# FFN RMSNorm statistics kept as token rows on four partition quadrants, with reworked sum and spread matmuls

A Trainium2 kernel in raw Bass, reviewed for correctness before it was run.

## The reference

~~~python
import jax, jax.numpy as jnp
from jax import lax
import numpy as np
D_MODEL = 1024
BATCH = 1
SEQ = 512
DEPTH = 2
CHUNK = 64
D_FF = 2816
SSD_WIDTH = D_MODEL // 2
SSD_HEAD_DIM = 64
SSD_HEADS = SSD_WIDTH // SSD_HEAD_DIM
SSD_GROUPS = 2
SSD_STATE = 64
SSD_CONV = 4
SSD_CONV_DIM = SSD_WIDTH + 2 * SSD_GROUPS * SSD_STATE
HG_WIDTH = D_MODEL - SSD_WIDTH
HG_HEADS = 8
HG_VAL_HEAD = HG_WIDTH // HG_HEADS
HG_KEY_HEAD = 64
HG_KEY_DIM = HG_HEADS * HG_KEY_HEAD
HG_CHUNK = 16
D_MIX = SSD_WIDTH + HG_WIDTH
D_PROJ = SSD_WIDTH + SSD_CONV_DIM + SSD_HEADS + 2 * HG_KEY_DIM + 2 * HG_WIDTH
NORM_EPS = 1e-6
kernel_name = "hymba_ssd_hgrn2_macaron_trunk"
def rmsnorm(x, w):
    xf = x.astype(jnp.float32)
    xf = xf * lax.rsqrt(jnp.mean(xf * xf, axis=-1, keepdims=True) + NORM_EPS)
    return (xf * w.astype(jnp.float32)).astype(x.dtype)
def swiglu(h, w_gate, w_up, w_down):
    return (jax.nn.silu(h @ w_gate) * (h @ w_up)) @ w_down
def chunk_state_scan(decay, contrib):
    decay_t = jnp.moveaxis(decay, 1, 0)
    contrib_t = jnp.moveaxis(contrib, 1, 0)
    def step(state, inp):
        d, c = inp
        return d * state + c, state
    _, prev = lax.scan(step, jnp.zeros_like(contrib_t[0]), (decay_t, contrib_t))
    return jnp.moveaxis(prev, 0, 1)
def causal_depthwise_conv(u, w, b):
    L = u.shape[1]
    upad = jnp.pad(u, ((0, 0), (SSD_CONV - 1, 0), (0, 0)))
    out = sum(upad[:, k:k + L] * w[k] for k in range(SSD_CONV))
    return out + b
def ssd_mixer(z, xbc_raw, dt_raw, conv_w, conv_b, dt_bias, a_log, d_skip, norm_w):
    Bsz, L, _ = z.shape
    nc = L // CHUNK
    R = SSD_HEADS // SSD_GROUPS
    xbc = jax.nn.silu(causal_depthwise_conv(xbc_raw, conv_w, conv_b))
    xs, Bm, Cm = jnp.split(xbc, [SSD_WIDTH, SSD_WIDTH + SSD_GROUPS * SSD_STATE], axis=-1)
    dt = jax.nn.softplus(dt_raw + dt_bias)
    A = -jnp.exp(a_log).reshape(SSD_GROUPS, R)
    xs = xs.reshape(Bsz, nc, CHUNK, SSD_GROUPS, R, SSD_HEAD_DIM)
    Bm = Bm.reshape(Bsz, nc, CHUNK, SSD_GROUPS, SSD_STATE)
    Cm = Cm.reshape(Bsz, nc, CHUNK, SSD_GROUPS, SSD_STATE)
    dt = dt.reshape(Bsz, nc, CHUNK, SSD_GROUPS, R)
    x_dt = xs * dt[..., None]
    a_cum = jnp.cumsum(dt * A, axis=2)
    causal = jnp.tril(jnp.ones((CHUNK, CHUNK), dtype=bool))[None, None, :, :, None, None]
    seg = a_cum[:, :, :, None] - a_cum[:, :, None, :]
    decay_ts = jnp.where(causal, jnp.exp(jnp.where(causal, seg, 0.0)), 0.0)
    cb = jnp.einsum('bctgn,bcsgn->bctsg', Cm, Bm)
    y_intra = jnp.einsum('bctsg,bctsgr,bcsgrp->bctgrp', cb, decay_ts, x_dt)
    decay_end = jnp.exp(a_cum[:, :, -1:] - a_cum)
    contrib = jnp.einsum('bcsgn,bcsgr,bcsgrp->bcgrpn', Bm, decay_end, x_dt)
    chunk_decay = jnp.exp(a_cum[:, :, -1])[..., None, None]
    s_prev = chunk_state_scan(chunk_decay, contrib)
    y_inter = jnp.einsum('bctgn,bcgrpn,bctgr->bctgrp', Cm, s_prev, jnp.exp(a_cum))
    y = y_intra + y_inter + d_skip.reshape(SSD_GROUPS, R)[:, :, None] * xs
    y = y.reshape(Bsz, L, SSD_WIDTH) * jax.nn.silu(z)
    yg = y.reshape(Bsz, L, SSD_GROUPS, SSD_WIDTH // SSD_GROUPS)
    yg = yg * lax.rsqrt(jnp.mean(yg * yg, axis=-1, keepdims=True) + NORM_EPS)
    return yg.reshape(Bsz, L, SSD_WIDTH) * norm_w
def hgrn2_mixer(q_raw, f_raw, i_raw, g_raw, lb, norm_w):
    Bsz, L, _ = q_raw.shape
    nc = L // HG_CHUNK
    kshp = (Bsz, nc, HG_CHUNK, HG_HEADS, HG_KEY_HEAD)
    lbh = lb.reshape(HG_HEADS, HG_KEY_HEAD)
    a = f_raw.reshape(kshp)
    q = jax.nn.silu(q_raw).reshape(kshp)
    f = lbh + (1.0 - lbh) * jax.nn.sigmoid(a)
    logf = jnp.log(f)
    k = (1.0 - lbh) * jax.nn.sigmoid(-a)
    v = i_raw.reshape(Bsz, nc, HG_CHUNK, HG_HEADS, HG_VAL_HEAD)
    b = jnp.cumsum(logf, axis=2)
    b_last = b[:, :, -1:]
    b_ref = b[:, :, HG_CHUNK // 2 - 1:HG_CHUNK // 2]
    qe_rel = q * jnp.exp(b - b_ref)
    ke_rel = k * jnp.exp(b_ref - b)
    kd = k * jnp.exp(b_last - b)
    mask = jnp.tril(jnp.ones((HG_CHUNK, HG_CHUNK), dtype=bool))
    scores = jnp.einsum('bcthd,bcshd->bchts', qe_rel, ke_rel)
    scores = jnp.where(mask, scores, 0.0)
    o_intra = jnp.einsum('bchts,bcshv->bcthv', scores, v)
    contrib = jnp.einsum('bcshd,bcshv->bchdv', kd, v)
    decay = jnp.exp(b_last[:, :, 0])[..., None]
    s_prev = chunk_state_scan(decay, contrib)
    o_inter = jnp.einsum('bcthd,bchdv->bcthv', q * jnp.exp(b), s_prev)
    o = (o_intra + o_inter).reshape(Bsz, L, HG_HEADS, HG_VAL_HEAD)
    o = o * lax.rsqrt(jnp.mean(o * o, axis=-1, keepdims=True) + NORM_EPS) * norm_w
    o = o * jax.nn.silu(g_raw.reshape(Bsz, L, HG_HEADS, HG_VAL_HEAD))
    return o.reshape(Bsz, L, HG_WIDTH)
def setup_inputs(seed: int = 0) -> dict:
    key = jax.random.key(seed)
    ks = jax.random.split(key, 24)
    f32 = jnp.float32
    def nrm(k, shape, fan_in):
        return jax.random.normal(k, shape, f32) * (fan_in ** -0.5)
    def gain(k, shape):
        return 1.0 + 0.05 * jax.random.normal(k, shape, f32)
    u = jax.random.uniform(ks[11], (DEPTH, SSD_HEADS), f32)
    dt0 = jnp.exp(u * (jnp.log(0.1) - jnp.log(0.001)) + jnp.log(0.001))
    dt_bias = dt0 + jnp.log(-jnp.expm1(-dt0))
    return {
        "x": jax.random.normal(ks[0], (BATCH, SEQ, D_MODEL), f32),
        "ffn1_norm": gain(ks[1], (DEPTH, D_MODEL)),
        "ffn1_w_gate": nrm(ks[2], (DEPTH, D_MODEL, D_FF), D_MODEL),
        "ffn1_w_up": nrm(ks[3], (DEPTH, D_MODEL, D_FF), D_MODEL),
        "ffn1_w_down": nrm(ks[4], (DEPTH, D_FF, D_MODEL), D_FF),
        "mix_norm": gain(ks[5], (DEPTH, D_MODEL)),
        "w_in": nrm(ks[6], (DEPTH, D_MODEL, D_PROJ), D_MODEL),
        "ssd_conv_w": nrm(ks[7], (DEPTH, SSD_CONV, SSD_CONV_DIM), SSD_CONV),
        "ssd_conv_b": 0.02 * jax.random.normal(ks[8], (DEPTH, SSD_CONV_DIM), f32),
        "ssd_dt_bias": dt_bias,
        "ssd_a_log": jnp.log(jax.random.uniform(ks[9], (DEPTH, SSD_HEADS), f32, 1.0, 16.0)),
        "ssd_d": gain(ks[10], (DEPTH, SSD_HEADS)),
        "ssd_norm_w": gain(ks[12], (DEPTH, SSD_WIDTH)),
        "hg_lb_logits": 0.5 * jax.random.normal(ks[13], (DEPTH, HG_KEY_DIM), f32),
        "hg_norm_w": gain(ks[14], (DEPTH, HG_VAL_HEAD)),
        "w_out": nrm(ks[15], (DEPTH, D_MIX, D_MODEL), D_MIX),
        "ffn2_norm": gain(ks[16], (DEPTH, D_MODEL)),
        "ffn2_w_gate": nrm(ks[17], (DEPTH, D_MODEL, D_FF), D_MODEL),
        "ffn2_w_up": nrm(ks[18], (DEPTH, D_MODEL, D_FF), D_MODEL),
        "ffn2_w_down": nrm(ks[19], (DEPTH, D_FF, D_MODEL), D_FF),
        "final_norm": gain(ks[20], (D_MODEL,)),
    }
def reference(x, ffn1_norm, ffn1_w_gate, ffn1_w_up, ffn1_w_down, mix_norm, w_in,
              ssd_conv_w, ssd_conv_b, ssd_dt_bias, ssd_a_log, ssd_d, ssd_norm_w,
              hg_lb_logits, hg_norm_w, w_out, ffn2_norm, ffn2_w_gate, ffn2_w_up,
              ffn2_w_down, final_norm):
    f32 = jnp.float32
    lb_p = jax.nn.softmax(hg_lb_logits.astype(f32), axis=0)
    lower_bounds = jnp.cumsum(lb_p, axis=0) - lb_p[0]
    split_idx = list(np.cumsum([SSD_WIDTH, SSD_CONV_DIM, SSD_HEADS,
                                HG_KEY_DIM, HG_KEY_DIM, HG_WIDTH])[:])
    for l in range(DEPTH):
        x = x + 0.5 * swiglu(rmsnorm(x, ffn1_norm[l]), ffn1_w_gate[l], ffn1_w_up[l], ffn1_w_down[l])
        h = rmsnorm(x, mix_norm[l])
        proj = (h @ w_in[l]).astype(f32)
        z, xbc, dt_raw, q_raw, f_raw, i_raw, g_raw = jnp.split(proj, split_idx, axis=-1)
        y_ssd = ssd_mixer(z, xbc, dt_raw, ssd_conv_w[l].astype(f32), ssd_conv_b[l].astype(f32),
                          ssd_dt_bias[l].astype(f32), ssd_a_log[l].astype(f32),
                          ssd_d[l].astype(f32), ssd_norm_w[l].astype(f32))
        y_hg = hgrn2_mixer(q_raw, f_raw, i_raw, g_raw, lower_bounds[l], hg_norm_w[l].astype(f32))
        y = jnp.concatenate([y_ssd, y_hg], axis=-1).astype(x.dtype)
        x = x + y @ w_out[l]
        x = x + 0.5 * swiglu(rmsnorm(x, ffn2_norm[l]), ffn2_w_gate[l], ffn2_w_up[l], ffn2_w_down[l])
    return rmsnorm(x, final_norm)
_drawn_inputs = setup_inputs
def setup_inputs(seed=0):
    import zlib
    import numpy as np
    out = dict(_drawn_inputs(seed))
    spreads = {}
    factors = {'ssd_conv_b': 2.851}
    for name, (base, spread) in spreads.items():
        noise = np.random.default_rng([zlib.crc32(name.encode()), seed]).standard_normal(out[name].shape)
        drawn = base * np.exp(spread * noise) if base else spread * noise
        out[name] = __import__('jax').numpy.asarray(drawn.astype(out[name].dtype))
    for name, factor in factors.items():
        out[name] = (out[name] * factor).astype(out[name].dtype)
    return out
~~~

## The kernel before

This version passed the check below.

Parts that the change does not touch are left out, as marked.

~~~python
import numpy as np
import concourse.bass as bass
from concourse import mybir
from concourse.alu_op_type import AluOpType as ALU
from contextlib import ExitStack
F32 = mybir.dt.float32
F32R = mybir.dt.float32r
I32 = mybir.dt.int32
ACT = mybir.ActivationFunctionType
AX = mybir.AxisListType
P = 128
DEPTH = 2
T = 512
TC = T // P
D = 1024
KD = D // P
FF = 2816
NJ = FF // P
SSD_W = 512
GN = 128
NP = 4
HALF = 64
CH = 16
CT = P // CH
CREF = CH // 2 - 1
EPS = 1e-6
BIG = 8e37
MAGIC = float(0x5F3759DF - 2 ** 22 - 2 ** 30)
NS = 4
BW = KD * P
UP_BLOCKS = 2 * NJ
DN_PIECES = [(0, 8), (8, 15), (15, 22)]
DN_BLOCKS = KD * len(DN_PIECES)
PROJ = ([("f", 0), ("f", 1), ("f", 2), ("f", 3), ("q", 0)]
# ... lines 35 to 37 left out
NPROJ = len(PROJ)
AT = {kp: n for n, kp in enumerate(PROJ)}
TURNS = [None, AT["B", 0], AT["C", 0], AT["g", 0]]
SCORES = [AT["q", 1], AT["q", 2], AT["q", 3], AT["xs", 0]]
OUTS = [AT["B", 0], AT["C", 0], AT["g", 0], AT["z", 0]]
VALUES_AFTER = 4
VALUES = 4
PBLOCKS = []
# ... lines 46 to 53 left out
MIX_ROWS = NPROJ + VALUES
# ... lines 55 to 57 left out
W = FFN2 + UP_BLOCKS + DN_BLOCKS
assert W % NS == 0 and MIX0 % NS == 0 and FFN2 % NS == 0
LAST_BLOCK = {n: MIX0 + i for i, (n, _, _) in enumerate(PBLOCKS)}
VALUES0 = MIX0 + PBLOCKS.index((-1, 0, 2))
assert VALUES0 + VALUES - 1 == LAST_BLOCK[-1]
WN = 0
CW = WN + 3 * KD
CB = CW + 6 * 4
SN = CB + 6
DC = SN + NP
HN = DC + NP
DTB = HN + 1
NEGA = DTB + 8
NIN = NEGA + 8
LB = NIN
OLB = LB + NP
NCOL = OLB + NP
CONV_B, CONV_C = 4, 5
LW = BW // 2
OUT_PIECES = [(half, c) for half in range(2) for c in range(TC)]
OUT_BANKS = (0, 1, 2, 3, 4, 5, 7, 6)
OUT_FRONT, OUT_BACK = (1, 2, 5, 7), (3, 4, 6, 8)
TANHS = ([("q", 0), ("q", 1), ("cv", "B"), ("q", 2), ("cv", "C"), ("q", 3), ("g", 0)]
         + [x for p in range(NP) for x in (("cv", p), ("z", p))] + [("g", 1), ("g", 2), ("g", 3)])
DVE_STEPS = 163
CONVS = ["B", "C", 0, 1, 2, 3]
# ... lines 84 to 88 left out
class Steps:
    def __init__(self, eng, sem):
        self.eng, self.sem, self.base, self.n = eng, sem, 0, 0
    def did(self, ins):
        ins.then_inc(self.sem, 1)
        self.n += 1
    def settle(self):
        self.eng.wait_ge(self.sem, self.base + self.n)
def trunk_kernel(nc, x_cols, cols, first_norm, logits, lead, up1, dn1, mix, dt_in, up2, dn2, out):
    ctx = ExitStack()
    with ctx:
        def sb(name, shape, dt=F32, at=ctx):
            return at.enter_context(nc.sbuf_tensor(name, shape, dt))
        def ev(name, per=0, before=0, credit=0):
            return Event(ctx.enter_context(nc.semaphore(name)), per, before, credit)
# ... lines 104 to 118 left out
        ROW = 4 * T
# ... lines 120 to 126 left out
        REGION = S0 + 62 * 1024
# ... lines 128 to 204 left out
        ps = ctx.enter_context(nc.psum_tensor("ps", [P, 8, T], F32))
# ... lines 206 to 211 left out
        DOWN, NORM = 4, 6
        MIXED = (4, 5, 1, 2, 4, 5, 7, 6)
# ... lines 214 to 246 left out
        dve_step = ctx.enter_context(nc.semaphore("dve_step"))
# ... lines 248 to 373 left out
        def _(pool):
            def made(ins, n):
                ins.then_inc(consts.sem, 1)
                pool.wait_ge(consts.sem, n)
            made(pool.memset(ident[:], 0.0), 1)
# ... lines 379 to 408 left out
        def _(act):
# ... lines 410 to 413 left out
            def squares(l, k):
                act.wait_ge(x_sum.sem, x_sum.upto(l, k - 1))
                act.activation(sq[:], x[:, k % KD, :], ACT.Square).then_inc(x_sq.sem, 1)
            def residual(l, k, gain, sum_first=False):
# ... lines 418 to 442 left out
            with act.Fori(0, DEPTH) as l:
# ... lines 444 to 659 left out
                ffn(1, FFN2, 2 * KD, WN + 2 * KD)
            act.wait_ge(norm_sum.sem, norm_sum.upto(DEPTH, 0))
            act.activation(rt[:], bank(NORM)[:, 0:TC], ACT.Ln, scale=1.0 / D, bias=first[:, 0:1])\
               .then_inc(last_log.sem, 1)
            act.wait_ge(last_log.sem, 1)
            act.activation(rt[:], rt[:], ACT.Exp, scale=-0.5).then_inc(last_exp.sem, 1)
            act.wait_ge(norm_rms.sem, norm_rms.upto(DEPTH, 0))
            for c in range(TC):
                act.wait_ge(out_turned.sem, OUT_FRONT[c])
                act.activation(stage[:, c, 0:T], bank(OUT_BANKS[c]), ACT.Copy,
                               scale=rt[:, c:c + 1]).then_inc(out_act.sem, 1)
        @block.vector
        def _(dve):
            own = Steps(dve, dve_step)
            did, settle = own.did, own.settle
            tt, ts, stt = dve.tensor_tensor, dve.tensor_scalar, dve.scalar_tensor_tensor
            def rsqrt(e, rms, bk, at, n, scale):
                src, minus_half, tmp = (bank(bk)[:, at + i * n:at + i * n + n] for i in range(3))
                did(ts(minus_half, src, -0.5 * scale, -0.5 * EPS, ALU.mult, ALU.add))
                settle()
                did(ts(rms[:].bitcast(I32), minus_half.bitcast(I32), -0.5, MAGIC, ALU.mult, ALU.add))
                for step in range(3):
                    settle()
                    did(tt(tmp, minus_half, rms[:], ALU.mult))
                    settle()
                    did(tt(tmp, tmp, rms[:], ALU.mult))
                    settle()
                    ins = stt(rms[:], tmp, 1.5, rms[:], ALU.add, ALU.mult)
                    if step < 2:
                        did(ins)
                    else:
                        ins.then_inc(e.sem, 1)
            def residual(l, k, gain, update, sum_first=False):
                update(k % KD).then_inc(x_tile.sem, 1)
                if sum_first:
                    sum_of_squares(l, k)
                low_part(l, k, gain)
                if not sum_first:
                    sum_of_squares(l, k)
            def low_part(l, k, gain):
                m = k % KD
                dve.wait_ge(x_high.sem, x_high.upto(l, k))
                stt(hlo[:, m, :], x[:, m, :], gain, hhi[:, m, :].bitcast(F32), ALU.mult, ALU.subtract)\
                    .then_inc(x_low.sem, 1)
            def sum_of_squares(l, k):
                m = k % KD
                dve.wait_ge(x_sq.sem, x_sq.upto(l, k))
                if m == 0:
                    dve.tensor_copy(acc[:], sq[:]).then_inc(x_sum.sem, 1)
                else:
                    dve.wait_ge(x_sum.sem, x_sum.upto(l, k - 1))
                    tt(acc[:], acc[:], sq[:], ALU.add).then_inc(x_sum.sem, 1)
            def norm(l, ph):
                dve.wait_ge(norm_sum.sem, norm_sum.upto(l, ph))
                rsqrt(norm_rms, rt, NORM, 0, TC, 1.0 / D)
            def norm_copy(l, ph):
                dve.wait_ge(norm_spread.sem, norm_spread.upto(l, ph))
                did(dve.tensor_copy(r[:], bank(NORM)))
            for e, n in ((g_out, 2), (u_out, 2), (proj_out, 3), (x_tile, 2), (tanh_used, 2)):
                for _ in range(n):
                    dve.sem_inc(e.sem, 1)
            dve.wait_ge(consts.sem, 10)
            did(tt(pick2[:], ident[0:40, 0:8], ident[0:40, 32:40], ALU.add))
            did(tt(sel[:], ident[:, 0:8], ident[:, 32:40], ALU.add))
            for i in (64, 96):
                settle()
                did(tt(sel[:], sel[:], ident[:, i:i + 8], ALU.add))
            def lead_low(m):
                q, part = m % NS, slice(m // NS * LW, m // NS * LW + LW)
                dve.wait_ge(high.sem if m >= NS else lead_high.sem, q + 1)
                tt(wlo[:, q, part], raw[:, q, part], whi[:, q, part].bitcast(F32), ALU.subtract)\
                    .then_inc(lead_split.sem, 1)
            def first_sum(m):
                dve.wait_ge(x_sq.sem, m + 1)
                if m == 1:
                    tt(acc[:], sq8[:, 0, :], sq8[:, 1, :], ALU.add).then_inc(x_sum.sem, 1)
                elif m:
                    dve.wait_ge(x_sum.sem, m)
                    tt(acc[:], acc[:], sq8[:, m, :], ALU.add).then_inc(x_sum.sem, 1)
            dve.sem_inc(x_sum.sem, 1)
            for m in range(KD):
                low_part(0, m - KD, first[:, m:m + 1])
                lead_low(m)
                if m == 1:
                    dve.wait_ge(loaded.sem, 32)
                    did(tt(lt[:, 0, :], lg[:, 0, :], lg[:, 1, :], ALU.max))
                    settle()
                    tt(lg[:], lg[:], lt[:, 0:1, :].to_broadcast([P, DEPTH, NP]), ALU.subtract)\
                        .then_inc(lg_max.sem, 1)
                if m >= NS:
# ... lines 750 to 752 left out
            with dve.Fori(0, DEPTH) as l:
# ... lines 754 to 759 left out
                def ready(e, k=0):
                    dve.wait_ge(e.sem, e.upto(l, k))
                def made(e, ins):
                    ins.then_inc(e.sem, 1)
                def alone():
                    settle()
                    did(dve.memset(spare[:], 0.0))
                def col(c):
                    return par[:, c:c + 1]
                def gate_bounds():
                    did(ts(par[:, CW:SN], par[:, CW:SN], 0.5, None, ALU.mult))
                    did(ts(par[:, NEGA:NEGA + 8], par[:, NEGA:NEGA + 8], -1.0, None, ALU.mult))
                    did(tt(lt[:, 0, :], lg[:, 0, :], lg[:, 1, :], ALU.add))
                    settle()
                    did(dve.reciprocal(lt[:, 1, :], lt[:, 0, :]))
                    settle()
                    did(tt(lp[:], lg[:], lt[:, 1:2, :].to_broadcast([P, DEPTH, NP]), ALU.mult))
                    settle()
                    did(tt(lt[:, 2, :], lp[:, 0, :], lp[:, 1, :], ALU.add))
                    did(tt(par_all[:, 0, LB:LB + NP], lp[:, 0, :], lp[:, 0, :], ALU.subtract))
                    settle()
                    did(tt(par_all[:, 1, LB:LB + NP], lt[:, 2, :], lp[:, 0, :], ALU.subtract))
                    settle()
                    did(dve.tensor_copy(par[:, LB:LB + NP], par_all[:, l, LB:LB + NP]))
                    did(ts(par[:, OLB:OLB + NP], par_all[:, l, LB:LB + NP], -1.0, 1.0, ALU.mult, ALU.add))
                def ffn(c, wb, k0, gain0):
                    norm(l, 2 * c)
                    norm_copy(l, 2 * c)
                    alone()
                    with dve.Fori(0, NJ // 2) as i:
                        for jj in range(2):
                            k = NJ * c + jj
                            dve.wait_ge(blk.sem, blk.upto(l, wb + 2 * jj) + NS * i)
                            made(g_out, tt(g2[:, jj, :], bank(jj), r[:], ALU.mult))
                            dve.wait_ge(blk.sem, blk.upto(l, wb + 2 * jj + 1) + NS * i)
                            made(u_out, tt(u2[:, jj, :], bank(2 + jj), r[:], ALU.mult))
                            dve.wait_ge(u_out.sem, u_out.upto(l, k) + 2 * i)
                            dve.wait_ge(silu_g.sem, silu_g.upto(l, k) + 2 * i)
                            made(hid, tt(u2[:, jj, :], g2[:, jj, :], u2[:, jj, :], ALU.mult))
                            dve.wait_ge(hid_high.sem, hid_high.upto(l, k) + 2 * i)
                            made(hid_low, tt(alo[:, 2 * i + jj, :], u2[:, jj, :],
                                             ahi[:, 2 * i + jj, :].bitcast(F32), ALU.subtract))
                    if c == 0:
                        gate_bounds()
                    else:
                        did(dve.memset(first[:, 0:1], EPS))
                        settle()
                        for m in range(KD):
                            ins = ts(gain_diag(m), ident[:], col(gain0 + m), None, ALU.mult)
                            if m < KD - 1:
                                did(ins)
                            else:
                                made(diag, ins)
                    for m in range(KD):
                        def down(m):
                            ready(blk, wb + UP_BLOCKS + 3 * m + 2)
                            return stt(x[:, m, :], bank(DOWN + m % 2), 0.5, x[:, m, :], ALU.mult, ALU.add)
                        residual(l, k0 + m, col(gain0 + m), down, c == 1 and m == KD - 1)
                ffn(0, 0, 0, WN)
# ... lines 819 to 821 left out
                dve.wait_ge(dtw_in.sem, dtw_in.upto(l, 15))
                made(dt_w, tt(wg[:, :, 0:8], dtw[:], par[:, WN:WN + KD].unsqueeze(2).to_broadcast([P, KD, 8]),
                              ALU.mult))
                norm(l, 1)
                def evac(n):
                    kind, p = PROJ[n]
# ... lines 828 to 833 left out
                    else:
                        before = [t for t in TANHS[:TANHS.index((kind, p))] if t[0] != "cv"]
                        if before:
                            ready(tanh_used, TANHS.index(before[-1]))
                        made(proj_out, stt(g2[:, 0, :], src, 0.5, r[:], ALU.mult, ALU.mult))
                def silu(kind, half, dst, e=None):
                    i = TANHS.index(kind)
                    ready(tanh, i)
                    made(tanh_used, stt(dst, th[:, i % 2, :], 1.0, half, ALU.add, ALU.mult))
                def gate_bound(p):
                    ready(f_exp, p)
                    made(f_gate, ts(km[:, p, :], km[:, p, :], BIG, None, ALU.min))
                def log_gate(p):
                    ready(f_log, p)
                    did(tt(b[:, p, :], b[:, p, :], vt[:, p, :], ALU.subtract))
                    settle()
                    made(f_sum, dve.tensor_tensor_scan(b[:, p, :], keep16[:], b[:, p, :], 0.0,
                                                       ALU.mult, ALU.add))
                def gate_key(p):
                    ready(f_inv, p)
                    did(tt(km[:, p, :], km[:, p, :], inv[p][:], ALU.mult))
                def each_tile(ap):
                    return ap.unsqueeze(1).to_broadcast([P, TC, 8])
                def in_heads(a):
                    return bank(3)[:, a * TC * 8:(a + 1) * TC * 8].rearrange("p (c h) -> p c h", c=TC)
                def dt_first():
                    ready(dt_tokens)
                    did(tt(dts[:, 0], in_heads(0), rt[:].unsqueeze(2).to_broadcast([P, TC, 8]), ALU.mult))
                    settle()
                    did(tt(dts[:, 0], dts[:, 0], each_tile(par[:, DTB:DTB + 8]), ALU.add))
                    settle()
                    made(dt_abs, stt(wend[:], dts[:, 0], -1.0, dts[:, 0], ALU.mult, ALU.min))
# ... lines 866 to 957 left out
                def hg_mask(p):
                    if p >= 2:
                        ready(o_done, p - 2)
                    for h in range(2):
                        ready(score, 2 * p + h)
                        alone()
                        made(score_masked, dve.copy_predicated(
                            in_tiles(sm[:, p % 2, h, :]),
                            causal[:].bitcast(I32).unsqueeze(1).to_broadcast([P, TC, P]),
                            in_tiles(bank(5 + h))))
                def hg_states(p):
                    ready(contrib, p)
                    did(dve.tensor_copy(hs[:, 0, :], bank(3)[:, 0:HALF]))
                    for c in range(1, TC - 1):
                        settle()
                        ins = stt(hs[:, c, :], hs[:, c - 1, :], dtile[:, TC * p + c:TC * p + c + 1],
                                  bank(3)[:, HALF * c:HALF * c + HALF], ALU.mult, ALU.add)
                        if c < TC - 2:
                            did(ins)
                        else:
                            made(state, ins)
                def cb_mask():
                    for g in range(2):
                        ready(cb, g)
                        made(cb_masked, tt(cbm[:, g], in_tiles(bank(5 + g)),
                                           causal[:].unsqueeze(1).to_broadcast([P, TC, P]), ALU.mult))
                def by_head(ap, p):
                    return ap[:, :, 2 * p:2 * p + 2].unsqueeze(3).to_broadcast([P, TC, 2, HALF])
                def ends():
                    ready(last_sums)
# ... lines 988 to 1002 left out
                def ssd_main(p):
                    g = p // 2
                    gg = slice(HALF * g, HALF * g + HALF)
                    for h in range(2):
                        ready(sums_exp, 2 * p + h)
# ... lines 1008 to 1011 left out
                def ssd_states(p):
                    g = p // 2
                    gg = slice(HALF * g, HALF * g + HALF)
                    ready(s_contrib, p)
                    did(dve.tensor_copy(st[gg, 1, :], bank(6)[gg, 0:P]))
                    for c in range(2, TC):
                        for h in range(2):
                            hh = slice(HALF * h, HALF * h + HALF)
                            if h == 0:
                                settle()
                            ins = stt(st[gg, c, hh], st[gg, c - 1, hh], eh[gg, h, c * P - P + P - 1:c * P - P + P],
                                      bank(6)[gg, (c - 1) * P + HALF * h:(c - 1) * P + HALF * h + HALF],
                                      ALU.mult, ALU.add)
                            if c == TC - 1 and h == 1:
                                made(s_state, ins)
                            else:
                                did(ins)
                def ssd_gate(p):
                    ready(y_done, p)
                    if p == 3:
                        ready(ssd_low, 0)
                    did(stt(y2[:, p % 3, :], xs[:, p % 2, :], col(DC + p), bank(7), ALU.mult, ALU.add))
                    settle()
                    made(y_gated, tt(y2[:, p % 3, :], y2[:, p % 3, :], zs[:, p % 2, :], ALU.mult))
                def group_add(g):
                    ready(y_sq, 2 * g + 1)
                    made(y_added, tt(sqb[:], sqb[:], sq[:], ALU.add))
                def group_rsqrt(g):
                    ready(group_sum, g)
                    rsqrt(group_norm, rg, 6, GROUP0, TC, 1.0 / (SSD_W // 2))
                def ssd_norm(p):
                    ready(group_spread, p // 2)
                    made(ssd_y, stt(y2[:, p % 3, :], y2[:, p % 3, :], col(SN + p), bank(7), ALU.mult, ALU.mult))
                def ssd_lo(p):
                    ready(ssd_high, p)
                    made(ssd_low, tt(slo[:, p, :], y2[:, p % 3, :], shi[:, p, :].bitcast(F32), ALU.subtract))
                def head_parts():
                    by_head = rh[:].rearrange("p (c h) -> p c h", c=TC)
                    did(dve.memset(rhl[:].bitcast(F32).rearrange("p c m -> p (c m)"), 0.0))
                    did(dve.tensor_copy(hpick[:], pick2[:].bitcast(F32).unsqueeze(2).to_broadcast([40, 2 * NP, HALF])))
                    settle()
                    ready(head_norm)
                    did(dve.tensor_copy(rhl[:, :, 0:8], by_head))
                    settle()
                    made(head_split, tt(rhl[:, :, 32:40], by_head, rhl[:, :, 0:8].bitcast(F32), ALU.subtract))
                def hg_norm(p, bk):
                    ready(head_spread, p)
                    made(head_used, stt(b[:, p, :], b[:, p, :], col(HN), bank(bk), ALU.mult, ALU.mult))
                    ready(head_used, p)
                def hg_gate(p):
# ... lines 1062 to 1073 left out
                did(dve.memset(df[1][:, :, 0], 0.0))
                did(ts(first8[:], keep16[:, 0:2 * NP * TC * CT:2], -1.0, 1.0, ALU.mult, ALU.add))
                did(ts(first4[:], keep16[:, 0:4 * NP * TC * CT // 2:4], -1.0, 1.0, ALU.mult, ALU.add))
                norm_copy(l, 1)
                settle()
                for n, (kind, pr) in enumerate(PROJ):
# ... lines 1080 to 1141 left out
                            hg_norm(0, 3)
                            hg_gate(0)
                            hg_lo(0)
                        if pr == 3:
                            hg_norm(1, 3)
                    if kind == "z":
                        ready(proj_out, n)
                        if pr == 0:
                            end_weights()
                        if pr == 3:
                            group_rsqrt(0)
                        ssd_inputs(pr)
                        silu(("z", pr), g2[:, 0, :], zs[:, pr % 2, :])
                        if pr:
                            ssd_gate(pr - 1)
                        ssd_main(pr)
                        if pr == 0:
                            ready(head_sum)
                            rsqrt(head_norm, rh, 7, 0, TC * 8, 1.0 / HALF)
                            head_parts()
                    if n == AT["g", 1]:
                        ssd_states(3)
                        ready(proj_out, n)
                        silu(("g", 1), g2[:, 0, :], gs[:, 1, :])
                        hg_gate(1)
                        ssd_norm(0)
                        ssd_norm(1)
                        hg_norm(2, 3)
                        hg_norm(3, 4)
                        hg_lo(1)
                    if n == AT["g", 2]:
                        ready(proj_out, n)
                        silu(("g", 2), g2[:, 0, :], gs[:, 0, :])
                        ssd_lo(0)
                        ssd_lo(1)
                        ssd_gate(3)
                        hg_gate(2)
# ... lines 1179 to 1188 left out
                for m in range(KD):
                    def mixed(m):
                        ready(blk, OUT0 + m)
                        return stt(x[:, m, :], bank(MIXED[m]), 1.0, x[:, m, :], ALU.mult, ALU.add)
                    residual(l, KD + m, col(WN + KD + m), mixed)
                ffn(1, FFN2, 2 * KD, WN + 2 * KD)
                assert own.n == DVE_STEPS, own.n
            own.base, own.n = ahead + DEPTH * DVE_STEPS, 0
            dve.wait_ge(last_log.sem, 1)
            minus_half, tmp = (bank(NORM)[:, i * TC:i * TC + TC] for i in (1, 2))
            did(ts(minus_half, bank(NORM)[:, 0:TC], -0.5 / D, -0.5 * EPS, ALU.mult, ALU.add))
            dve.wait_ge(last_exp.sem, 1)
            settle()
            did(tt(tmp, minus_half, rt[:], ALU.mult))
            settle()
            did(tt(tmp, tmp, rt[:], ALU.mult))
            settle()
            stt(rt[:], tmp, 1.5, rt[:], ALU.add, ALU.mult).then_inc(norm_rms.sem, 1)
            dve.wait_ge(norm_rms.sem, norm_rms.upto(DEPTH, 0))
            for c in range(TC):
                dve.wait_ge(out_turned.sem, OUT_BACK[c])
                dve.tensor_scalar(stage[:, c, T:2 * T], bank(OUT_BANKS[TC + c]), rt[:, c:c + 1], None,
                                  ALU.mult).then_inc(out_dve.sem, 1)
        @block.tensor
        def _(pe):
            mm = pe.matmul
            pe.wait_ge(consts.sem, 10)
            def products(dst, q, piece, moving, start, stop):
                s = slice(piece * P, piece * P + P)
                mh, ml = moving
                mm(dst, whi[:, q, s], mh, start=start, stop=False)
                mm(dst, whi[:, q, s], ml, start=False, stop=False)
                return mm(dst, wlo[:, q, s], mh, start=False, stop=stop)
            def norm_products(l, ph):
                pe.wait_ge(x_sum.sem, x_sum.upto(l, KD * ph - 1))
                for c in range(TC):
                    last = mm(bank(NORM)[:, c:c + 1], acc[:, c * P:(c + 1) * P], ones[:, 0:1],
                              start=True, stop=True)
                last.then_inc(norm_sum.sem, 1)
            def spread(e, dst, rms):
                for c in range(TC):
                    last = mm(dst[:, c * P:(c + 1) * P], rms[:, c:c + 1].to_broadcast([P, P]), ident[:],
                              start=True, stop=True)
                last.then_inc(e.sem, 1)
            def norm_spreads(l, ph):
                pe.wait_ge(norm_rms.sem, norm_rms.upto(l, ph))
                spread(norm_spread, bank(NORM), rt)
            def h_tile(k):
                return hhi[:, k, :], hlo[:, k, :]
            with pe.Fori(0, DEPTH) as l:
                def ready(e, k=0):
                    pe.wait_ge(e.sem, e.upto(l, k))
                def norm_steps(ph, n, k):
                    if n == 0 and k in (0, KD - 1):
                        ready(x_low, KD * ph - KD + (KD - 2 if k == 0 else KD - 1))
                    if (n, k) == (0, 5):
                        norm_products(l, ph)
                    if (n, k) == (1, 3):
                        norm_spreads(l, ph)
                def ffn(c, wb):
                    ph = 2 * c
                    def begin(i, q):
                        jj, kind = q // 2, q % 2
                        free = (g_out, u_out)[kind]
                        pe.wait_ge(free.sem, free.upto(l, NJ * c + jj - 2) + 2 * i)
                        pe.wait_ge(split.sem, split.upto(l, wb + q) + NS * i)
                    def begin_lead(q):
                        jj, kind = q // 2, q % 2
                        free = (g_out, u_out)[kind]
                        pe.wait_ge(free.sem, free.upto(l, NJ * c + jj - 2))
                        pe.wait_ge(lead_split.sem, q + 1)
                        pe.wait_ge(split.sem, l * (W + q + 1) + 1)
                    def tile_products(q, k):
                        return products(bank(2 * (q % 2) + q // 2), q, k, h_tile(k), k == 0, k == KD - 1)
                    def up_staggered():
                        for step in range(KD + NS - 1):
                            for q in range(NS):
                                k = step - q
                                if k == 0:
                                    if c == 0:
                                        begin_lead(q)
                                    else:
                                        begin(0, q)
                                        if q in (1, 2):
                                            ready(x_tile, KD + MIXED.index(3 - q))
                                if c == 0 and k == KD // 2:
                                    ready(split, wb + q)
                                if q == 0 and k < KD:
                                    ready(x_low, KD * ph - KD + k)
                                if 0 <= k < KD:
                                    last = tile_products(q, k)
                                if k == KD - 1:
                                    last.then_inc(blk.sem, 1)
                            if step == KD - 2:
                                norm_products(l, ph)
                            if step == KD:
                                norm_spreads(l, ph)
                    def up(i):
                        for q in range(NS):
                            begin(i, q)
                            for k in range(KD):
                                last = tile_products(q, k)
                            last.then_inc(blk.sem, 1)
                    up_staggered()
                    written_out = 3 if c == 0 else 0
                    for i in range(1, 1 + written_out):
                        up(i)
                    with pe.Fori(1 + written_out, NJ // 2) as i:
                        up(i)
                    with pe.Fori(0, 2) as i:
                        for mm4 in range(4):
                            pe.wait_ge(x_tile.sem, x_tile.upto(l, KD * ph + mm4 - 2) + 4 * i)
                            for s, (j0, j1) in enumerate(DN_PIECES):
                                w = wb + UP_BLOCKS + 3 * mm4 + s
                                ready(hid_low, NJ * c + j1 - 1)
                                pe.wait_ge(split.sem, split.upto(l, w) + 12 * i)
                                for j in range(j0, j1):
                                    last = products(bank(DOWN + mm4 % 2), w % NS, j - j0,
# ... lines 1307 to 1309 left out
                def cols_of(c):
                    return slice(c * P, (c + 1) * P)
                def values(i, w):
                    q = w % NS
                    for c in range(TC):
                        for kk in range(2):
                            k = 2 * i + kk
                            rows = slice(kk * T, kk * T + T)
                            mm(bank(4 + c), hhi[:, k, cols_of(c)], whi[:, q, rows], start=k == 0, stop=False)
                            mm(bank(4 + c), hlo[:, k, cols_of(c)], whi[:, q, rows], start=False, stop=False)
                            last = mm(bank(4 + c), hhi[:, k, cols_of(c)], wlo[:, q, rows],
                                      start=False, stop=k == KD - 1)
                    last.then_inc(blk.sem, 1)
                def dt_products():
                    ready(dt_w)
                    for k in range(KD):
                        g = 32 * (k % 4)
                        last = mm(bank(7)[g:g + 32, :], wg[:, k, :], x[:, k, :], start=k < 4, stop=k >= 4)
                    last.then_inc(dt_raw.sem, 1)
                def dt_select():
                    ready(dt_copied)
                    for c in range(TC):
                        last = mm(bank(3)[:, c * 8:c * 8 + 8], dtq[:, cols_of(c)], sel[:], start=True, stop=True)
                    last.then_inc(dt_tokens.sem, 1)
                def dt_cumulate():
                    ready(dt_made)
                    mm(bank(3)[:, TC * 8:2 * TC * 8], causal[:], dts[:, 1].rearrange("p c h -> p (c h)"),
                       start=True, stop=True).then_inc(dt_sums.sem, 1)
                def chunk_ends():
                    ready(dt_tok)
                    mm(bank(3)[:, 2 * TC * 8:3 * TC * 8], ident[:, P - 1:P].to_broadcast([P, P]),
                       dts[:, 1].rearrange("p c h -> p (c h)"), start=True, stop=True).then_inc(last_sums.sem, 1)
                def sums_turn():
                    ready(to_end)
                    for c in range(TC):
                        last = mm(bank(3)[0:40, cols_of(c)], ahl[:, c, :].bitcast(F32), ident[:], start=True, stop=True)
                    last.then_inc(acb_turned.sem, 1)
                def b_turn():
                    ready(tanh_used, TANHS.index(("cv", "B")))
                    for c in range(TC):
                        last = pe.transpose(bank(4)[:, cols_of(c)], bf[:, cols_of(c)], ident[:])
                    last.then_inc(b_turned.sem, 1)
                def cb_products():
                    ready(tanh_used, TANHS.index(("cv", "C")))
                    ready(score_masked, 5)
                    for c in range(TC):
                        for g in range(2):
                            gg = slice(HALF * g, HALF * g + HALF)
                            last = mm(bank(5 + g)[:, cols_of(c)], bf[gg, cols_of(c)], cf[gg, cols_of(c)],
                                      start=True, stop=True)
                            if c == TC - 1:
                                last.then_inc(cb.sem, 1)
# ... lines 1362 to 1434 left out
                def ssd_turn(p):
# ... lines 1436 to 1450 left out
                    for h in range(2):
                        k = 2 * p + h
                        mm(bank(4 + h), pick2[:, k:k + 1].to_broadcast([40, P]), acbs[:],
                           start=True, stop=True).then_inc(sums.sem, 1)
                def ssd_contribs(p):
                    gg = slice(HALF * (p // 2), HALF * (p // 2) + HALF)
# ... lines 1457 to 1504 left out
                def head_spreads(p, bk):
# ... lines 1506 to 1509 left out
                    mm(bank(bk), hpick[:, 2 * p:2 * p + 2, :].rearrange("r h m -> r (h m)"), hrow[:],
                       start=True, stop=True).then_inc(head_spread.sem, 1)
                def group_sums(g):
                    ready(y_added, g)
# ... lines 1514 to 1587 left out
                SOON, LATE = (0, 1, 4, 5, 6), (7, 2, 3)
# ... lines 1589 to 1626 left out
            FRONT, BACK = range(KD // 2), range(KD // 2, KD)
            pe.wait_ge(diag.sem, diag.upto(DEPTH - 1, 0))
            pe.wait_ge(x_tile.sem, x_tile.upto(DEPTH - 1, 3 * KD - 2))
            for c in range(2):
                turn(c, FRONT).then_inc(out_turned.sem, 1)
# ... lines 1632 to 1637 left out
            turn(3, FRONT).then_inc(out_turned.sem, 1)
            pe.wait_ge(norm_rms.sem, norm_rms.upto(DEPTH, 0))
            turn(TC + 3, BACK).then_inc(out_turned.sem, 1)
def kernel(**inputs):
# ... lines 1642 to 1658 left out
    cols = np.concatenate([
# ... lines 1660 to 1663 left out
        np.tile(a["hg_norm_w"], (1, 2))[:, :, None],
# ... lines 1665 to 1685 left out
    aps = [nc.dram_tensor(f"in_{k}", v.shape, mybir.dt.from_np(v.dtype), kind="ExternalInput").ap()
           for k, v in arrays.items()]
    out = nc.dram_tensor("out_0", a["x"].shape, F32, kind="ExternalOutput").ap()
# ... lines 1689 to 1692 left out
~~~

## The change

The FFN norm now gathers its per-token sums of squares as rows instead of columns. Four 32-wide ones matmuls put token chunk c on partitions 32c to 32c+31 of the norm bank. The vector engine refines the reciprocal root on the resulting [128, 128] block into `acc[:, 0:P]`. Four one-row matmuls then broadcast rows 0, 32, 64 and 96 over all partitions, so neither the identity matrix nor `acc` as a stationary operand is needed. The mixer norm, the group and head norms and the final norm keep the column form, and `rsqrt` now takes an access pattern.

~~~diff
--- before.py
+++ after.py
@@ -676,16 +676,16 @@
             def rsqrt(e, rms, bk, at, n, scale):
                 src, minus_half, tmp = (bank(bk)[:, at + i * n:at + i * n + n] for i in range(3))
                 did(ts(minus_half, src, -0.5 * scale, -0.5 * EPS, ALU.mult, ALU.add))
                 settle()
-                did(ts(rms[:].bitcast(I32), minus_half.bitcast(I32), -0.5, MAGIC, ALU.mult, ALU.add))
+                did(ts(rms.bitcast(I32), minus_half.bitcast(I32), -0.5, MAGIC, ALU.mult, ALU.add))
                 for step in range(3):
                     settle()
-                    did(tt(tmp, minus_half, rms[:], ALU.mult))
-                    settle()
-                    did(tt(tmp, tmp, rms[:], ALU.mult))
-                    settle()
-                    ins = stt(rms[:], tmp, 1.5, rms[:], ALU.add, ALU.mult)
+                    did(tt(tmp, minus_half, rms, ALU.mult))
+                    settle()
+                    did(tt(tmp, tmp, rms, ALU.mult))
+                    settle()
+                    ins = stt(rms, tmp, 1.5, rms, ALU.add, ALU.mult)
                     if step < 2:
                         did(ins)
                     else:
                         ins.then_inc(e.sem, 1)
@@ -710,9 +710,9 @@
                     dve.wait_ge(x_sum.sem, x_sum.upto(l, k - 1))
                     tt(acc[:], acc[:], sq[:], ALU.add).then_inc(x_sum.sem, 1)
             def norm(l, ph):
                 dve.wait_ge(norm_sum.sem, norm_sum.upto(l, ph))
-                rsqrt(norm_rms, rt, NORM, 0, TC, 1.0 / D)
+                rsqrt(norm_rms, rt[:], NORM, 0, TC, 1.0 / D)
             def norm_copy(l, ph):
                 dve.wait_ge(norm_spread.sem, norm_spread.upto(l, ph))
                 did(dve.tensor_copy(r[:], bank(NORM)))
             for e, n in ((g_out, 2), (u_out, 2), (proj_out, 3), (x_tile, 2), (tanh_used, 2)):
@@ -782,9 +782,10 @@
                     settle()
                     did(dve.tensor_copy(par[:, LB:LB + NP], par_all[:, l, LB:LB + NP]))
                     did(ts(par[:, OLB:OLB + NP], par_all[:, l, LB:LB + NP], -1.0, 1.0, ALU.mult, ALU.add))
                 def ffn(c, wb, k0, gain0):
-                    norm(l, 2 * c)
+                    dve.wait_ge(norm_sum.sem, norm_sum.upto(l, 2 * c))
+                    rsqrt(norm_rms, acc[:, 0:P], NORM, 0, P, 1.0 / D)
                     norm_copy(l, 2 * c)
                     alone()
                     with dve.Fori(0, NJ // 2) as i:
                         for jj in range(2):
@@ -1037,9 +1038,9 @@
                     ready(y_sq, 2 * g + 1)
                     made(y_added, tt(sqb[:], sqb[:], sq[:], ALU.add))
                 def group_rsqrt(g):
                     ready(group_sum, g)
-                    rsqrt(group_norm, rg, 6, GROUP0, TC, 1.0 / (SSD_W // 2))
+                    rsqrt(group_norm, rg[:], 6, GROUP0, TC, 1.0 / (SSD_W // 2))
                 def ssd_norm(p):
                     ready(group_spread, p // 2)
                     made(ssd_y, stt(y2[:, p % 3, :], y2[:, p % 3, :], col(SN + p), bank(7), ALU.mult, ALU.mult))
                 def ssd_lo(p):
@@ -1156,9 +1157,9 @@
                             ssd_gate(pr - 1)
                         ssd_main(pr)
                         if pr == 0:
                             ready(head_sum)
-                            rsqrt(head_norm, rh, 7, 0, TC * 8, 1.0 / HALF)
+                            rsqrt(head_norm, rh[:], 7, 0, TC * 8, 1.0 / HALF)
                             head_parts()
                     if n == AT["g", 1]:
                         ssd_states(3)
                         ready(proj_out, n)
@@ -1218,8 +1219,21 @@
                 mh, ml = moving
                 mm(dst, whi[:, q, s], mh, start=start, stop=False)
                 mm(dst, whi[:, q, s], ml, start=False, stop=False)
                 return mm(dst, wlo[:, q, s], mh, start=False, stop=stop)
+            def norm_rows(l, ph):
+                pe.wait_ge(x_sum.sem, x_sum.upto(l, KD * ph - 1))
+                for c in range(TC):
+                    last = mm(bank(NORM)[32 * c:32 * c + 32, 0:P], ones[:, 0:1].to_broadcast([P, 32]),
+                              acc[:, c * P:(c + 1) * P], start=True, stop=True)
+                last.then_inc(norm_sum.sem, 1)
+            def norm_row_spreads(l, ph):
+                pe.wait_ge(norm_rms.sem, norm_rms.upto(l, ph))
+                for c in range(TC):
+                    row = slice(32 * c, 32 * c + 1)
+                    last = mm(bank(NORM)[:, c * P:(c + 1) * P], ones[row, 0:1].to_broadcast([1, P]), acc[row, 0:P],
+                              start=True, stop=True)
+                last.then_inc(norm_spread.sem, 1)
             def norm_products(l, ph):
                 pe.wait_ge(x_sum.sem, x_sum.upto(l, KD * ph - 1))
                 for c in range(TC):
                     last = mm(bank(NORM)[:, c:c + 1], acc[:, c * P:(c + 1) * P], ones[:, 0:1],
@@ -1279,11 +1293,11 @@
                                     last = tile_products(q, k)
                                 if k == KD - 1:
                                     last.then_inc(blk.sem, 1)
                             if step == KD - 2:
-                                norm_products(l, ph)
+                                norm_rows(l, ph)
                             if step == KD:
-                                norm_spreads(l, ph)
+                                norm_row_spreads(l, ph)
                     def up(i):
                         for q in range(NS):
                             begin(i, q)
                             for k in range(KD):
~~~

## The check

The check is the build for the chip, then a run in the instruction-level simulator with its race detector on. The run must end, and the outputs must be finite and agree with the reference within bounds. The ways it can end:

A. it passes
B. a data race: two accesses to the same memory (SBUF, PSUM or DRAM) that nothing orders, a PSUM bank conflict among them
C. a semaphore race: a wait that different increments can meet, or an increment or clear that is not ordered with a wait and can change what the wait sees
D. deadlock or hang: instructions wait on each other for ever, whether the build finds the cycle, the simulator stops, or the run times out
E. NaN or inf turns up in an output or on the way
F. wrong values: finite, but they differ from the reference by more than the check allows
G. a read of memory that was never written or still holds another tile's data, or an access out of bounds
H. the build refuses the kernel: no space, an operand or instruction that the hardware rules do not allow, or a check of the builder such as low-precision accumulation
I. the chip stops the program with an error

## The review, before the run

**Layout and values.** `norm_rows` writes `bank(NORM)[32 * c:32 * c + 32, 0:P]` from a ones stationary operand [128, 32] and `acc[:, c * P:(c + 1) * P]`. Row 32c, column j therefore holds the sum for token 128c+j. The four calls cover all 128 partitions and 128 columns, which is exactly what `rsqrt(..., acc[:, 0:P], NORM, 0, P, ...)` reads. Scratch takes columns 128–255 and 256–383, inside the 512-column bank. The spread writes all 512 columns before `norm_copy` reads them. The numbers are right.

**`acc` reused as the result.**
- Its last sum increments `x_sum`, and PE waits for that.
- PE's last read increments `norm_sum`, and DVE waits for that before `rsqrt` overwrites `acc`.
- The third Newton step increments `norm_rms`, and `norm_row_spreads` waits for it.
- The spread increments `norm_spread`, and DVE waits for it in `norm_copy`. That wait comes long before `dve.tensor_copy(acc[:], sq[:])` starts the next sum.

Every hand-over is closed, on both trips and for ph 0 and 2.

**`rt`.** The FFN no longer writes it. `norm(l, 1)` still fills it for the mixer spread and for `dt_first`, and the final norm rewrites it on ACT after `norm_sum`. No shown reader needs the FFN value.

**Counts.** `rsqrt` issues the same number of `did` calls, so `DVE_STEPS = 163` holds. `norm_sum`, `norm_rms` and `norm_spread` still rise once per phase.

**Callers of `rsqrt`.** `rt[:]`, `rg[:]` and `rh[:]` are passed as access patterns at every call shown, so `rms.bitcast(I32)` is fine.

**DVE operands.** Each instruction has one PSUM tensor input and all start at partition 0.

**Column tiles in `norm_rows`.** Four outputs share bank 6 but sit in different quadrants. `dt_products` already does this with `bank(7)[g:g+32, :]`. `start=True` clears only each output's own quadrant.

**Bank 6 against DVE.** The last mixed tile is read from bank 6 before its square enters `x_sum`, so `norm_rows` is ordered behind that read.

**Row tiles in `norm_row_spreads`: the least trusted place.** The operands are `ones[row, 0:1].to_broadcast([1, P])` and `acc[row, 0:P]` with `row = slice(32 * c, 32 * c + 1)`. Each product contracts over one partition, starting at 0, 32, 64 and 96. That makes four different row tiles of the array, each 128 columns wide.

All four write `bank(NORM)[:, c * P:(c + 1) * P]`. This is one bank, bank 6, and all four quadrants, with only the columns differing. Nothing stands between them; only the last increments a semaphore.

The Trainium skill, "TensorE: Matmul & The Clock Gate", says that matmuls on distinct row groups run concurrently, with starts about 4 ns apart. The Trainium skill, "PSUM — Partial Sum Buffer", says that two row tiles may not write one bank and quadrant at the same time. It adds that software must order them, and that distinct columns do not help. It reports a collision error from four fp32 columns per matmul upward; here there are 128.

The old `spread` contracted over all 128 partitions against `ident`, so its four matmuls shared the whole array and could not overlap. Elsewhere the visible code keeps row tiles in separate banks: `cb_products` sends rows 0–63 to bank 5 and rows 64–127 to bank 6. There is no visible precedent for the new pattern.

The open question is whether the race detector models overlap within PE, or treats all matmuls as ordered by program order. If it models row tiles, the first spread of layer 0 (c=0 against c=1) is reported. If it does not, the values are correct and the run passes.

**Build.** Start partition 96 with one row is a legal tile position, and stride-0 stationary operands already exist in this kernel. A refusal is unlikely.

Chances: A 36%, B 50%, C 1%, D 1%, E 1%, F 3%, G 1%, H 6%, I 1%.

Forecast: B

## The result

The version failed with a data race.

~~~text
PsumBankConflict: PSUM bank conflict (core 0): PE WRITE(ps) and the earlier PE WRITE(ps) both use PSUM bank 6, partitions 0-31, and nothing orders them: the earlier instruction is PE instruction #92 and engine PE is only synchronized with PE instructions through #70. PSUM collision: two Tensor Engine matmuls from different row tiles (stationary operands at SBUF partitions 0 and 32, tiling mode 32x128) write the same PSUM bank quadrant (partitions 0-127 and 0-127) without ordering. The PE array runs different row tiles of one tiling mode concurrently; on trn2 this is NRT error 1004 (PSUM_COLLISION) at 4 or more fp32 columns per matmul and silently wrong sums at 1-2 columns. Order the two with a semaphore wait, or put them on different banks. (neuron-cc's scheduler fences such pairs, in a pass concourse does not run; Tile serializes the accesses to each PSUM bank.)
Prior Instruction I-4379 :  PE Matmult wait:S[norm_rms]>=R[PE_tmp_4376] out=[dt.float32@ps_set+3072:[[4096, 128], [1, 128]]] in=[dt.float32@acc_set:[[512, 1], [1, 128]], dt.float32@ones_set:[[1, 1], [0, 128]]] start_tensor_calc=True stop_tensor_calc=True tile_size=(32, 128) tile_position=(0, 0) 
Current Instruction I-4380 :  PE Matmult out=[dt.float32@ps_set+3200:[[4096, 128], [1, 128]]] in=[dt.float32@acc_set+16384:[[512, 1], [1, 128]], dt.float32@ones_set+32:[[1, 1], [0, 128]]] start_tensor_calc=True stop_tensor_calc=True tile_size=(32, 128) tile_position=(32, 0) 
~~~

## The repair

A later version passed the same check. Against the failing version:

~~~diff
--- before.py
+++ after.py
@@ -1223,21 +1223,20 @@
             def norm_rows(l, ph):
                 pe.wait_ge(x_sum.sem, x_sum.upto(l, KD * ph - 1))
                 for c in range(TC):
                     last = mm(bank(NORM)[32 * c:32 * c + 32, 0:P], ones[:, 0:1].to_broadcast([P, 32]),
                               acc[:, c * P:(c + 1) * P], start=True, stop=True)
                 last.then_inc(norm_sum.sem, 1)
             def norm_row_spreads(l, ph):
                 pe.wait_ge(norm_rms.sem, norm_rms.upto(l, ph))
                 for c in range(TC):
-                    row = slice(32 * c, 32 * c + 1)
-                    last = mm(bank(NORM)[:, c * P:(c + 1) * P], ones[row, 0:1].to_broadcast([1, P]), acc[row, 0:P],
-                              start=True, stop=True)
+                    last = mm(bank(NORM)[:, c * P:(c + 1) * P], ident[:, 32 * c:32 * c + 1].to_broadcast([P, P]),
+                              acc[:, 0:P], start=True, stop=True)
                 last.then_inc(norm_spread.sem, 1)
             def norm_products(l, ph):
                 pe.wait_ge(x_sum.sem, x_sum.upto(l, KD * ph - 1))
                 for c in range(TC):
                     last = mm(bank(NORM)[:, c:c + 1], acc[:, c * P:(c + 1) * P], ones[:, 0:1],
                               start=True, stop=True)
                 last.then_inc(norm_sum.sem, 1)
             def spread(e, dst, rms):
                 for c in range(TC):
~~~

## Why

The fault is in `norm_row_spreads`. It takes `row = slice(32 * c, 32 * c + 1)` and issues `ones[row, 0:1].to_broadcast([1, P])` against `acc[row, 0:P]`. The contraction runs over a single partition, which starts at 0, 32, 64 or 96 for the four values of c. The start partition of the operands picks the row tile of the PE array, so the four matmuls use four different row tiles, each 128 columns wide.

All four write `bank(NORM)[:, c * P:(c + 1) * P]`. `NORM` is 6, so they all write bank 6 on all 128 partitions; only the columns differ. Nothing orders one against the next: only the final one carries `last.then_inc(norm_spread.sem, 1)`, and PE waits on nothing between them.

The message matches c=0 and c=1. The outputs start at `ps_set+3072` and `ps_set+3200`. 3072 is 6 × 512, the start of bank 6, and 3200 is 128 columns further. The second moving operand is `acc_set+16384`, which is 32 partitions of 512 elements. The tile positions are (0, 0) and (32, 0), and both have `tile_size=(32, 128)`.

The instruction numbers can be counted out, if matmuls are numbered from 1.
- Steps 0 to 6 of `up_staggered` issue 1+2+3+4+4+4+4 = 22 tile products of three matmuls, which is 66.
- `norm_rows` follows at step `KD - 2` as #67 to #70.
- Step 7 issues four tile products and step 8 three, so 21 more matmuls, #71 to #91.
- The first spread is then #92, the number in the message.

This is the first FFN of the first layer trip. The wait on `norm_rms` brings PE level with #70: DVE raised that semaphore after waiting for `norm_sum`, which #70 increments. That wait comes before #92 and says nothing about #92 itself, so the second spread has no order against the first.

The repair replaces the stationary operand with `ident[:, 32 * c:32 * c + 1].to_broadcast([P, P])` and the moving operand with `acc[:, 0:P]`. Each matmul now contracts over all 128 partitions and occupies the whole array, as the older `spread` did. There are no separate row tiles left to overlap.

The values stay the same. Output row m, column j is the sum over k of ident[k, 32c] · acc[k, j], which is acc[32c, j]. The other 127 rows are multiplied by zero, so they must be finite. They are: `norm_rows` fills 32 partitions per chunk, all 128 in total, and `rsqrt` works on the whole [128, 128] block.

This is a cure and not a silencing, because the overlapping pair no longer exists. It is the only change in the repair. `norm_rows`, the reuse of `acc`, and the access-pattern form of `rsqrt` are unchanged in the version that passed. `norm_rows` also places four tiles in bank 6, but those are column tiles in different quadrants, and the checker passed them before it reached #92.

The failing run stopped at its first conflict. It does not show the later pairs, the second FFN, or whether the failing version's numbers would have been right.

## On a chip

By the Trainium skill, "PSUM — Partial Sum Buffer", two TensorE writes from different row tiles of one tiling mode into one bank and quadrant raise a PSUM collision, error 1004, at four or more fp32 columns per matmul; here there are 128, and the tool message says the same. The harm should therefore be real wherever the two matmuls overlap, but no chip run is shown.

## The review in hindsight

The review was right, down to the pair: "the first spread of layer 0 (c=0 against c=1) is reported". The deciding step was to turn the slice `32 * c` into a tile position: "That makes four different row tiles of the array, each 128 columns wide". It then checked the destination bank and found that only the last matmul increments a semaphore.

Two comparisons supported this. The old `spread` contracted over 128 partitions and could not overlap with itself. `cb_products` sends its two row halves to banks 5 and 6.

It also separated the column tiles of `norm_rows`, which are safe by quadrant, from the row tiles of `norm_row_spreads`. The run bore that out. Its remaining doubt, whether the checker models overlap inside PE, could not be settled from the kernel's code.

## What to carry to other kernels

When a matmul's contraction is cut to a few partitions, work out the row tile from the start partition of its operands. Column tiles in different quadrants of one bank are a different case and passed here.
